# A change to a kernel

A Trainium2 kernel in Tile. Each change is traced through the code before it is run; then its result is given, and at the end why.

## The inputs

From the reference program:

~~~python
D_MODEL = 2048
BATCH = 1
SEQ = 512
DEPTH = 1
HEAD_DIM = 128
N_HEADS_A = D_MODEL // 256
N_KV_A = max(1, N_HEADS_A // 4)
N_HEADS_B = D_MODEL // 256
GRID_W = 64
NA_ROWS = 8
NA_COLS = 16
Q_BLOCK = 128
ROPE_THETA = 10000.0
ROPE_AXIS_DIM = HEAD_DIM // 2
D_FF = -(-(8 * D_MODEL) // (3 * 256)) * 256
NORM_EPS = 1e-6
IN_SPLITS = (
    N_HEADS_A * HEAD_DIM,
    N_KV_A * HEAD_DIM,
    N_KV_A * HEAD_DIM,
    N_HEADS_B * HEAD_DIM,
    N_HEADS_B * HEAD_DIM,
    N_HEADS_B * HEAD_DIM,
    D_MODEL,
    D_MODEL,
)
D_IN = sum(IN_SPLITS)
kernel_name = "hybrid_gqa_natten_gated_encoder_block"
_drawn_inputs = setup_inputs
def setup_inputs(seed: int = 0) -> dict:
    key = jax.random.key(seed)
    ks = jax.random.split(key, 20)
    f32 = jnp.float32
    D = D_MODEL
    def w(k, shape, fan_in):
        return jax.random.normal(k, shape, f32) * (fan_in ** -0.5)
    def gain(k, shape):
        return 1.0 + 0.05 * jax.random.normal(k, shape, f32)
    return {
        "x": jax.random.normal(ks[0], (BATCH, SEQ, D), f32),
        "c": jax.random.normal(ks[1], (BATCH, D), f32),
        "w_ada": w(ks[2], (DEPTH, D, 6 * D), D) * 0.5,
        "b_ada": 0.02 * jax.random.normal(ks[3], (DEPTH, 6 * D), f32),
        "norm1_w": gain(ks[4], (DEPTH, D)),
        "w_in": w(ks[5], (DEPTH, D, D_IN), D),
        "q_norm_w": gain(ks[6], (DEPTH, HEAD_DIM)),
        "k_norm_w": gain(ks[7], (DEPTH, HEAD_DIM)),
        "nat_rpb": 0.1 * jax.random.normal(ks[8], (DEPTH, N_HEADS_B, 2 * NA_ROWS - 1, 2 * NA_COLS - 1), f32),
        "w_oa": w(ks[9], (DEPTH, N_HEADS_A * HEAD_DIM, D), N_HEADS_A * HEAD_DIM),
        "w_ob": w(ks[10], (DEPTH, N_HEADS_B * HEAD_DIM, D), N_HEADS_B * HEAD_DIM),
        "w_out": w(ks[11], (DEPTH, D, D), D),
        "norm2_w": gain(ks[12], (DEPTH, D)),
        "w_ffn_gate": w(ks[13], (DEPTH, D, D_FF), D),
        "w_ffn_up": w(ks[14], (DEPTH, D, D_FF), D),
        "w_ffn_down": w(ks[15], (DEPTH, D_FF, D), D_FF),
        "final_w": gain(ks[16], (D,)),
    }
def setup_inputs(seed=0):
    import zlib
    import numpy as np
    out = dict(_drawn_inputs(seed))
    spreads = {}
    factors = {'b_ada': 3.074,
     'norm1_w': 8.0,
     'q_norm_w': 8.0,
     'k_norm_w': 8.0,
     'nat_rpb': 8.0,
     'norm2_w': 3.782}
    for name, (base, spread) in spreads.items():
        noise = np.random.default_rng([zlib.crc32(name.encode()), seed]).standard_normal(out[name].shape)
        drawn = base * np.exp(spread * noise) if base else spread * noise
        out[name] = __import__('jax').numpy.asarray(drawn.astype(out[name].dtype))
    for name, factor in factors.items():
        out[name] = (out[name] * factor).astype(out[name].dtype)
    return out
~~~

## The kernel

This version passes the check below. Parts that the changes do not touch are left out, as marked.

~~~python
import functools
import itertools
from contextlib import ExitStack
import numpy as np
import concourse.bass as bass
import concourse.tile as tile
from concourse import mybir
from concourse._compat import with_exitstack
from concourse.masks import make_identity
F32 = mybir.dt.float32
F32R = mybir.dt.float32r
AF = mybir.ActivationFunctionType
ALU = mybir.AluOpType
AX = mybir.AxisListType
P = 128
D = 2048
T = 512
NT = T // P
KT = D // P
HD = 128
GRID_W = 64
ROWS = T // GRID_W
WIN = 16
HALF = WIN // 2
DFF = 5632
FT = DFF // P
# ... lines 27 to 29 left out
QA, KA, VA, QB, KB, VB, GA, GB = 0, 1024, 1280, 1536, 2560, 3584, 4608, 6656
RPB_R, RPB_C = 2 * ROWS - 1, 2 * WIN - 1
TB_PAD = 240
TB_LEN = 945
TB_RUN = 720
# ... lines 35 to 43 left out
    col = (t % GRID_W).astype(np.float32)
# ... lines 45 to 65 left out
def encoder_block(ctx: ExitStack, tc, xp, c, vrows, w_mod, w_gmod, b_ada, w_in, q_norm_w, k_norm_w, tb,
                  w_oa, w_ob, w_out, w_gate, w_up, w_down, final_w, rope, wmask, out):
    nc = tc.nc
    V, S, G = nc.vector, nc.scalar, nc.gpsimd
    const = ctx.enter_context(tc.tile_pool(name="const", bufs=1))
    small = ctx.enter_context(tc.tile_pool(name="small", bufs=4))
# ... lines 72 to 74 left out
    wp = tc.alloc_tile_pool(name="wp", bufs=3, side="right")
    io = tc.alloc_tile_pool(name="io", bufs=3, side="right")
    wbufs = {"raw": 4, "w": 3, "pad": 0, "at": 0}
    def wtile(tag):
        at = wbufs["at"]
        return wp.tile([P, 1024 + wbufs["pad"]], F32R, tag=tag, name=tag, bufs=wbufs["w"])[:, at:at + 1024]
    dram = ctx.enter_context(tc.tile_pool(name="dram", bufs=1, space=bass.MemoryType.DRAM))
    def bank(tag):
        return ps.tile([P, 512], F32, tag=tag, name=tag, bufs={"mm": 4, "S": 2, "T": 1, "Y": 1}[tag])
# ... lines 84 to 90 left out
    def split(hi, lo, src, eng=V):
        ins = S.activation(hi, src, AF.Copy)
        if wbufs.get("pin"):
            tc.keep_in_program_order(ins)
        eng.tensor_sub(lo, src, hi)
    def pair(pool, tag, width, bufs):
        return (pool.tile([P, width], F32R, tag=tag + "h", name=tag + "h", bufs=bufs),
                pool.tile([P, width], F32R, tag=tag + "l", name=tag + "l", bufs=bufs))
    def mm3(o, lh, ll, rh, rl, start, stop, **kw):
        nc.tensor.matmul(o, lh, rh, start=start, stop=False, **kw)
        nc.tensor.matmul(o, lh, rl, start=False, stop=False, **kw)
        nc.tensor.matmul(o, ll, rh, start=False, stop=stop, **kw)
    def unit(w, k0, nk, c0, ncol, buf=()):
        pool, tag, bufs = buf or (wp, "raw", wbufs["raw"])
        raw = pool.tile([P, 1024], F32, tag=tag, name=tag, bufs=bufs)
# ... lines 106 to 108 left out
    def wsplit(w, k0, nk, c0, ncol, eng=V):
        raw, _ = unit(w, k0, nk, c0, ncol)
        hi, lo = wtile("whi"), wtile("wlo")
        split(hi[:, :nk * ncol], lo[:, :nk * ncol], raw, eng)
        v = lambda t: t[:, :nk * ncol].rearrange("p (k n) -> p k n", k=nk)
        return v(hi), v(lo)
    def raw_tile(name):
        return wp.tile([P, 1024], F32, tag="raw", name=name, bufs=wbufs["raw"])
    bg = []
    later = []
    between = []
# ... lines 120 to 122 left out
    def pump():
# ... lines 124 to 131 left out
    def form1(ws, c0, g, xs, banks, evac, eng=V):
        nk = 8 // g
        n = len(xs)
        for k0 in range(0, n, nk):
            m = min(nk, n - k0)
            for w, bs in zip(ws, banks):
                hi, lo = wsplit(w, k0, m, c0, g * P, eng)
                for kk in range(m):
                    xh, xl = xs[k0 + kk]
                    for j in range(g):
                        sl = slice(j * P, (j + 1) * P)
# ... lines 143 to 148 left out
    def form2(w, c0, xs, evac, r0=0, eng=V, tiles=range(NT), tags=("mm",) * NT):
        n = len(xs)
        banks = {i: bank(t) for i, t in zip(tiles, tags)}
        for k0 in range(0, n, 2):
            m = min(2, n - k0)
            hi, lo = wsplit(w, r0 + k0, m, c0, 512, eng)
            for kk in range(m):
                xh, xl = xs[k0 + kk]
                for i in tiles:
                    sl = slice(i * P, (i + 1) * P)
                    mm3(banks[i], xh[:, sl], xl[:, sl], hi[:, kk], lo[:, kk], k0 + kk == 0, k0 + kk == n - 1)
            step()
            pump()
        for i in tiles:
            evac(i, banks[i])
# ... lines 164 to 177 left out
    def square(src, acc):
        junk = io.tile([P, 512], F32, tag="io", name="junk")
        return S.activation(junk, src, AF.Square, accum_out=acc)
    def row_rstd(acc):
        ssq = small.tile([P, 1], F32, tag="ssq", name="ssq")
        V.reduce_sum(ssq, acc, axis=AX.X)
# ... lines 184 to 189 left out
    pin = tc.keep_in_program_order
# ... lines 191 to 200 left out
    vrow = io.tile([P, 512], F32, tag="io", name="vrow")[:112, :P]
# ... lines 202 to 224 left out
        V.tensor_scalar(b_s, b_s, 1.0, None, op0=ALU.add)
    abuf = []
    def gate_sums(g, q, acc):
        G.memset(acc, 0.0)
        col = (2 + 3 * g) * D + q * 512
        nc.sync.dma_start(acc[0:1, :], b_ada[:, col:col + 512])
        for k0 in range(0, KT, 2):
            _, r3 = unit(w_gmod, k0, 2, g * D + q * 512, 512, abuf)
            for e in range(2):
                tc.keep_in_program_order(V.scalar_tensor_tensor(
                    acc, r3[:, e], cact[:, k0 + e:k0 + e + 1], acc, op0=ALU.mult, op1=ALU.add))
            yield
    def gate_row(dst, q, acc, tag):
        hi, lo = (io.tile([P, 512], F32R, tag="io", name="ada_s") for _ in range(2))
        split(hi, lo, acc)
        y = bank(tag)
        nc.tensor.matmul(y, ones_r, hi, start=True, stop=False)
        nc.tensor.matmul(y, ones_r, lo, start=False, stop=True)
        o = io.tile([P, 512], F32, tag="io", name="ada_o")
        S.activation(o[0:1, :], y[0:1, :], AF.Copy)
        nc.sync.dma_start(dst[q], o[0:1, :])
    def gate1(q):
        acc = io.tile([P, 512], F32, tag="acc", name="acc", bufs=2)
# ... lines 248 to 252 left out
    def ada_mod(m, k, cb, to, pool, tag, bufs, mine=lambda ins: ins):
        s, b_s, nw, t, b_t = to
        y = small.tile([P, 2, 2], F32, tag="mod", name="mod")
        for j in range(2):
            r0 = (2 * m + 1 - j) * D + k * P
            for e in range(2):
                es = slice(e * 1024, (e + 1) * 1024)
                raw = pool.tile([P, 1024], F32, tag=tag, name="araw", bufs=bufs)
# ... lines 261 to 296 left out
        for _ in range(n):
# ... lines 298 to 315 left out
    def h_tile(k):
# ... lines 317 to 321 left out
        at = dict(scale=s1[:, k:k + 1], bias=t1[:, k:k + 1])
        S.activation(h[:, :T], tp, AF.Identity, **at)
        hf = io.tile([P, T], F32, tag="io", name="hf")
# ... lines 325 to 327 left out
    def kv_w(k, n):
        hi, lo = wsplit(w_in, k, n, KA, 512)
        wkv.update({k + e: (hi[:, e], lo[:, e]) for e in range(n)})
    def kv_mm(k):
        for i in range(NT):
            sl = slice(i * P, (i + 1) * P)
# ... lines 334 to 338 left out
    def block(c0, b, i, ws, ks, a0, k):
        sl = slice(i * P, (i + 1) * P)
# ... lines 341 to 346 left out
    def group_w(c0, a0, k):
        ws = {}
        for k0 in range(a0, k + 1, 2):
            m = min(2, k + 1 - k0)
            hi, lo = wsplit(w_in, k0, m, c0, 512)
# ... lines 352 to 356 left out
    kqw = [wtile(t) for t in ("whi", "wlo")]
# ... lines 358 to 360 left out
    A, B = (QA, GA), (GA + 512, GA + 1024, GA + 1536)
# ... lines 362 to 374 left out
    for m, (ks, work, sums, tiles) in enumerate(stages):
        ahead = []
        if m == 1:
            c0, a0, k = B[0], 0, 1
            ws = group_w(c0, a0, k)
# ... lines 380 to 387 left out
        for groups, a0, k in work:
            for c0 in groups:
                if m == 0:
                    ws = {0: wq} if c0 == QA else group_w(c0, a0, k)
                elif not (ahead and n == 0):
                    ws = group_w(c0, a0, k)
                for i in range(4):
# ... lines 395 to 400 left out
                    acc = accs[c0][i]
# ... lines 402 to 420 left out
    def gates(dst, base, j0, j1, eng=V):
# ... lines 422 to 431 left out
            junk = io.tile([P, 512], F32, tag="io", name="junk")[:, :HD]
            S.activation(junk, src[:, h * HD:(h + 1) * HD], AF.Square, accum_out=acc[:, h:h + 1])
    def norm_rope(src, nh, i, r, w, dst):
# ... lines 435 to 438 left out
        for h in range(nh):
            hs = slice(h * HD, (h + 1) * HD)
# ... lines 441 to 448 left out
        hi, lo = (d.rearrange("p (h t) -> p h t", h=nh)[:, :, i * P:(i + 1) * P] for d in dst)
# ... lines 450 to 453 left out
        for i, src in enumerate(srcs):
# ... lines 455 to 477 left out
    def softmax(pool, src, scale, w, bufs=2):
        mx = small.tile([P, 1], F32, tag="mx", name="mx")
        V.reduce_max(mx, src, axis=AX.X)
# ... lines 481 to 483 left out
        S.activation(e, src, AF.Exp, bias=mx, scale=scale, accum_out=sm)
        rs = small.tile([P, 1], F32, tag="rs", name="rs")
        V.reciprocal(rs, sm)
        if w == T:
            S.activation(e, e, AF.Copy, scale=rs)
        else:
            V.tensor_scalar(e, e, rs, None, op0=ALU.mult)
        return e
    def att_a(h, q, j, kv):
        kh, kl = (t[:, kv * T:(kv + 1) * T] for t in kT)
        vs = slice(kv * HD, (kv + 1) * HD)
        pts = []
        for i in range(NT):
            if i % 2 == 0:
                pts.append(pair(p_a, "pt", 2 * T, 3))
            sl = slice(j * T + i * P, j * T + (i + 1) * P)
            sc = bank("S")
            mm3(sc, q[0][:, sl], q[1][:, sl], kh, kl, True, True)
            e = softmax(p_a, sc, SCALE, T)
            tp = bank("T")
            for k in range(NT):
                nc.tensor.transpose(tp[:, k * P:(k + 1) * P], e[:, k * P:(k + 1) * P], ident)
            hi, lo = (t.rearrange("p (k q) -> p k q", k=NT)[:, :, i % 2 * P:(i % 2 + 1) * P] for t in pts[-1])
            split(hi, lo, tp.rearrange("p (k q) -> p k q", k=NT))
        yb = bank("Y")
        for n, pt in enumerate(pts):
            ys = yb[:, n * 256:(n + 1) * 256]
            for k in range(NT):
                ks = slice(k * 256, (k + 1) * 256)
                mm3(ys, vA[k][0][:, vs], vA[k][1][:, vs], pt[0][:, ks], pt[1][:, ks], k == 0, k == NT - 1)
# ... lines 514 to 516 left out
    q = pair(p_a, "q", 4 * T, 1)
    for i, r in enumerate(rstds(q1, 4)):
        between.extend((None, functools.partial(norm_rope, q1[i], 4, i, r, nw["q"], q)))
# ... lines 520 to 524 left out
    g1_d = [dram.tile([1, 512], F32, name=f"g1d{q}") for q in range(4)]
    g2_d = [dram.tile([1, 512], F32, name=f"g2d{q}") for q in range(4)]
    p_ar = tc.alloc_tile_pool(name="p_ar", bufs=1, side="right")
    abuf[:] = [p_ar, "araw", 2]
    bg.extend(ada_mod(1, k, cb, (s2, b_sc2, n2, t2, b_sh2), *abuf) for k in range(KT))
    bg.extend(gate1(q) for q in range(4))
    gates(sg_b, GB, 4, 12)
    p_b = tc.alloc_tile_pool(name="p_b", bufs=1, side="right")
    msk = p_b.tile([P, 7 * P], F32, name="msk")
    nc.sync.dma_start(msk, wmask)
    KR = [(0, 2), (0, 3), (1, 4), (2, 4)]
    MS = [3 * P, 0, 0, 5 * P]
    def bias_of(h):
        raw = p_b.tile([P, 768], F32, tag="braw", name="braw", bufs=1)[:, :TB_RUN]
        for cc in range(WIN):
            o = (WIN - 1 - cc) * RPB_R
            nc.sync.dma_start(raw[cc * ROWS:(cc + 1) * ROWS, :], tb[h * ROWS:(h + 1) * ROWS, o:o + TB_RUN])
        bm = p_b.tile([P, 7 * P], F32, tag="bm", name="bm", bufs=2)
        r3 = raw.rearrange("p (c r) -> p c r", r=RPB_R)
        for o, b0, nb in ((0, 0, 3), (3, 1, 2), (5, 0, 2)):
            sl = slice(o * P, (o + nb) * P)
            G.tensor_add(bm[:, sl].rearrange("p (c r) -> p c r", r=ROWS),
                         r3[:, b0 * WIN:(b0 + nb) * WIN, :ROWS],
                         msk[:, sl].rearrange("p (c r) -> p c r", r=ROWS))
        return bm
    def att_b(h, q, k, v, vs):
        bm = bias_of(h)
        pt = [t.rearrange("p (k q) -> p k q", k=NT) for t in pair(p_b, "pt", NT * T, 1)]
        for i in range(NT):
            sl = slice(i * P, (i + 1) * P)
            k0, k1 = KR[i]
            w = (k1 - k0) * P
            sc = bank("S")
            ks = slice(k0 * P, k1 * P)
            mm3(sc[:, :w], q[0][:, sl], q[1][:, sl], k[0][:, ks], k[1][:, ks], True, True)
            s = p_b.tile([P, 384], F32, tag="sb", name="sb", bufs=2)[:, :w]
            V.scalar_tensor_tensor(s, sc[:, :w], SCALE, bm[:, MS[i]:MS[i] + w], op0=ALU.mult, op1=ALU.add)
            e = softmax(p_b, s, 1.0, w, 3)
            tp = bank("T")
            for j in range(k1 - k0):
                nc.tensor.transpose(tp[:, j * P:(j + 1) * P], e[:, j * P:(j + 1) * P], ident)
            split(pt[0][:, k0:k1, sl], pt[1][:, k0:k1, sl], tp[:, :w].rearrange("p (k q) -> p k q", q=P))
        yb = bank("Y")
        qr = {0: (0, 2), 1: (0, 3), 2: (1, 4), 3: (2, 4)}
        for n, kk in enumerate((1, 2, 0, 3)):
            a, b = qr[kk]
            qs = slice(a * P, b * P)
            mm3(yb[:, qs], v[kk][0][:, vs], v[kk][1][:, vs], pt[0][:, kk, qs], pt[1][:, kk, qs],
                n == 0, n == NT - 1, skip_group_check=True)
        keep_y(8 + h, yb)
        pump()
    for half in range(2):
        v = [pair(p_b, "v", 512, NT) for _ in range(NT)]
        form2(w_in, VB + half * 512, hT, lambda i, b: split(*v[i], b))
        for hp in range(2):
            h0 = half * 4 + hp * 2
            qk = [pair(p_b, "qk", T, 6) for _ in range(4)]
            form1([w_in], QB + h0 * HD, 2, hT, [[bank("mm"), bank("mm")]], lambda w, j, b: split(*qk[j], b))
            form1([w_in], KB + h0 * HD, 2, hT, [[bank("mm"), bank("mm")]], lambda w, j, b: split(*qk[2 + j], b))
            for j in range(2):
                att_b(h0 + j, qk[j], qk[2 + j], v, slice((hp * 2 + j) * HD, (hp * 2 + j + 1) * HD))
    p_b.release()
    p_y = tc.alloc_tile_pool(name="p_y", bufs=1, side="right")
    yT = [pair(p_y, f"y{k}", T, 1) for k in range(KT)]
    for h in range(KT):
        yr = p_y.tile([P, T], F32, tag="yr", name="yr", bufs=2)
        nc.sync.dma_start(yr, y_d[h])
        split(*yT[h], yr)
    gates(sg_b, GB, 12, KT)
    p_cb.release()
    p_h.release()
    gpool = tc.alloc_tile_pool(name="gpool", bufs=1, side="left")
    gate = gpool.tile([P, D], F32, name="gate1")
    p_m = tc.alloc_tile_pool(name="p_m", bufs=1, side="left")
    mT = [pair(p_m, f"m{k}", T, 1) for k in range(KT)]
    def gated(src, dst):
        def evac(w, j, b):
            g = io.tile([P, T], F32, tag="io", name="g")
            nc.sync.dma_start(g, src[j])
            S.activation(g, g, AF.Sigmoid)
            o = p_y.tile([P, T], F32, tag="o", name="o", bufs=4)
            V.tensor_mul(o, g, b)
            dst.append(o)
        return evac
    for j in range(0, KT, 2):
        ma, mb = [], []
        form1([w_oa], j * P, 2, yT[:8], [[bank("mm"), bank("mm")]], gated(sg_a[j:], ma))
        form1([w_ob], j * P, 2, yT[8:], [[bank("mm"), bank("mm")]], gated(sg_b[j:], mb))
        for e in range(2):
            V.tensor_add(ma[e], ma[e], mb[e])
            split(*mT[j + e], ma[e])
    x2_d = dram.tile([P, NT, D], F32, name="x2d")
    sqp = [small.tile([P, 2, 4], F32, tag=f"sq{n}", name=f"sq{n}", bufs=1) for n in range(2)]
    sq2 = [sqp[i // 2][:, i % 2] for i in range(NT)]
    x2, n3, p_r, p_z = [], [], None, None
    def switch():
        nonlocal wp, io, p_r, p_z
        while bg:
            pump()
        p_y.release()
        abuf.clear()
        p_ar.release()
        io.release()
        wp.release()
        wp = tc.alloc_tile_pool(name="wf", bufs=1, side="right", reuse_waits="tile")
        io = tc.alloc_tile_pool(name="io2", bufs=3, side="right", reuse_waits="tile")
        wbufs.update(raw=5, w=5, pad=64)
        p_z = tc.alloc_tile_pool(name="p_z", bufs=1, side="right", reuse_waits="tile")
# ... lines 633 to 644 stand in the diff
            o = io.tile([P, 512], F32, tag="io", name="ro")
            V.tensor_mul(o, b, g[:, cs])
            eng.tensor_add(x2[i][:, cs], x2[i][:, cs], o)
            if ssq:
                square(x2[i][:, cs], ssq[i][:, cc:cc + 1])
            if keep is not None:
                nc.sync.dma_start(keep[:, i, cs], x2[i][:, cs])
        return evac
    OTHER = ("S", "S", "T", "Y")
    for cc in range(3):
        form2(w_out, cc * 512, mT, residual(cc, gate, sq2, G, x2_d), tags=OTHER if cc % 2 else ("mm",) * NT)
    ORDER = (1, 2, 3, 5, 6, 7, 4)
    HALVES = ((1,), (2, 3), (5, 6), (7, 4)), ((1,), (2, 4), (5, 6), (7, 3))
    BANK = {1: "mm", 2: "mm", 3: "mm", 5: "mm", 6: "S", 7: "S", 4: "Y"}
    def form_pool(name, side):
        return tc.alloc_tile_pool(name=name, bufs=1, side=side, reuse_waits="tile")
    def half(t, n=2):
        return t.rearrange("p (a q n) -> p a q n", q=2, n=256) if n == 2 else t.rearrange("p (q n) -> p q n", q=2)
    def split7(parts, tiles, kinds):
        d = {}
        for (src, views), (hi, lo), rs in zip(parts, tiles, kinds):
            split(hi, lo, src)
# ... lines 667 to 673 stand in the diff
            rt.append((raw, r3[:, :, :256], r3[:, :, 256:]))
        (_, b11, b12), (r1, b21, b22) = rt
        ta = wp.tile([P, 1024], F32, tag="ta", name="ta", bufs=2)
        tb = wp.tile([P, 1024], F32, tag="tb", name="tb", bufs=1)
        t1, t2_ = (half(ta)[:, a] for a in range(2))
        t3, t4 = (half(tb)[:, a] for a in range(2))
# ... lines 680 to 686 stand in the diff
        g0 = [t[:, :512].rearrange("p (q n) -> p q n", q=2) for t in hl[0]]
        return split7(((b11, (lambda t: t,)), (r1, (col(0), col(1))), (ta, (blk(0), blk(1))), (tb, (blk(0), blk(1)))),
                      [g0] + hl[1:], HALVES[0])
    def group7(wsrc, xs, order, dst):
        bk = {r: bank(BANK[r]) for r in ORDER}
        for n, s in enumerate(order):
            w = wsrc(s)
            for r in ORDER:
                (wh, wl), (xh, xl) = w[r], xs[s][r]
                for q in range(2):
                    for c in range(2):
                        o = bk[r][:, c * 256:(c + 1) * 256]
                        cs = slice(c * P, (c + 1) * P)
                        first, last = n == 0 and q == 0 and c == 0, n == len(order) - 1 and q == 1
                        mm3(o, wh[:, q, cs], wl[:, q, cs], xh[:, q], xl[:, q], first, last, skip_group_check=True)
        p = {r: b.rearrange("p (c n) -> p c n", c=2) for r, b in bk.items()}
        (d11, d12), (d21, d22) = dst
        with tc.high_priority():
            p1 = io.tile([P, 512], F32, tag="io", name="p1").rearrange("p (c n) -> p c n", c=2)
            S.activation(p1, p[1], AF.Copy)
            V.tensor_add(d11, p[2], p1)
            V.tensor_add(d21, p[6], p1)
            V.tensor_add(d12, p[5], d21)
            V.tensor_add(d12, p[3], d12)
            V.tensor_add(d21, p[7], d21)
            V.tensor_add(d22, p[5], d21)
            V.tensor_sub(d21, d21, p[4])
    SU = KT // 4
    FU = FT // 4
    turn = itertools.cycle("SST")
    blk = lambda t: t.rearrange("p (q n) -> p q n", q=2)
    hx = {s: {} for s in range(SU)}
    eo = {}
    def h2_half(s, t, e, tiles):
        eo[s, t] = e
        for a in range(2):
            tp = bank(next(turn))
            for q in range(2):
                k = 4 * s + 2 * a + q
                for i in range(2 * t, 2 * t + 2):
                    src = n3[i][:, (k - 12) * P:(k - 11) * P] if k >= 12 else x2[i][:, k * P:(k + 1) * P]
                    nc.tensor.transpose(tp[:, q * 256 + i % 2 * P:q * 256 + i % 2 * P + P], src, ident)
            for q in range(2):
                k = 4 * s + 2 * a + q
                dst, src = e[:, a * 512 + q * 256:a * 512 + (q + 1) * 256], tp[:, q * 256:(q + 1) * 256]
                if q:
                    V.tensor_scalar(dst, src, s2[:, k:k + 1], t2[:, k:k + 1], op0=ALU.mult, op1=ALU.add)
                else:
                    S.activation(dst, src, AF.Identity, scale=s2[:, k:k + 1], bias=t2[:, k:k + 1])
        for a, r, (hi, lo) in zip(range(2), ((1, 2), ("21", 4))[t], tiles):
            split(hi, lo, e[:, a * 512:(a + 1) * 512])
            hx[s][r] = (blk(hi), blk(lo))
    def normed(n):
        ssq = small.tile([P, 2], F32, tag="ssq2", name="ssq2")
        V.reduce_sum(ssq, sqp[n], axis=AX.X)
        r = rsqrt_mean(ssq, D, 2)
        for c0, c1 in ((0, 512), (512, 1536), (1536, D)):
            for j in range(2):
                i = 2 * n + j
                src = x2[i][:, c0:c1]
                dst = n3[i] if c1 == D else src
                if j:
                    S.activation(dst, src, AF.Copy, scale=r[:, j:j + 1])
                else:
                    V.tensor_scalar(dst, src, r[:, j:j + 1], None, op0=ALU.mult)
    def two(pool, tag):
        return [pool.tile([P, 512], F32R, tag=tag + t, name=tag + t) for t in "hl"]
    def last_group(pr):
        form2(w_out, 3 * 512, mT, lambda i, b: residual(3, gate, sq2, V if i % 2 else G, x2_d)(i, b), tiles=pr,
              tags=("mm", "mm") if pr[0] else ("S", "S"))
        normed(pr[0] // 2)
    def early(s):
        e = p_z.tile([P, 1024], F32, tag="ze", name="ze") if s == 0 else raw_tile("eo")
        h2_half(s, 0, e, [two(p_z, f"z{s}{a}") for a in range(2)])
    last_group((0, 1))
    wu = {}
    def w_units(s):
        wbufs["at"] = 16
        for e in range(2):
            wu[s, e] = wsplit(w_gate, 4 * s + 2 * e, 2, 0, 512)
    between.extend((None, None, None, None, lambda: early(0), None, None, lambda: (w_units(0), early(1))))
    last_group((2, 3))
    p_m.release()
    gpool.release()
    f_a = form_pool("f_a", "left")
    fb = {}
    xt2 = {(s, n): [f_a.tile([P, 1024], F32R, tag=f"x{s}{n}{t}", name=f"x{s}{n}{t}") for t in "hl"]
           for s in range(SU - 1) for n in (2, 3) if (s, n) != (2, 3)}
    def s_forms(s):
        e0, e1 = eo.pop((s, 0)), eo.pop((s, 1))
        a11, a12, a21, a22 = e0[:, :512], e0[:, 512:], e1[:, :512], e1[:, 512:]
        sa = wp.tile([P, 1024], F32, tag="ta", name="sa", bufs=2)
        sb = wp.tile([P, 1024], F32, tag="tb", name="sb", bufs=1)
        V.tensor_add(sa[:, :512], a21, a22)
        V.tensor_sub(sa[:, 512:], sa[:, :512], a11)
        G.tensor_sub(sb[:, :512], a11, a21)
        G.tensor_sub(sb[:, 512:], a12, sa[:, 512:])
        for n, src, rs in ((2, sa, (5, 6)), (3, sb, (7, 3))):
            if (s, n) not in xt2:
                xt2[s, n] = [(f_a if s < SU - 1 else fb[0]).tile([P, 1024], F32R, tag=f"x{s}{n}{t}", name=f"x{s}{n}{t}")
                             for t in "hl"]
            hi, lo = xt2[s, n]
            split(hi, lo, src)
            for j, r in enumerate(rs):
                hx[s][r] = (blk(hi[:, j * 512:(j + 1) * 512]), blk(lo[:, j * 512:(j + 1) * 512]))
    banks = [bank("mm") for _ in range(4)]
    def classical(s, t, part=(0, 1)):
        for f2 in part:
            for e in range(2):
                hi, lo = wu[s, e]
                xh, xl = hx[s][((1, 2), ("21", 4))[t][e]]
                for q in range(2):
                    for f in (2 * f2, 2 * f2 + 1):
                        fs = slice(f * P, (f + 1) * P)
                        first, last = (s, e, q, t) == (0, 0, 0, 0), (s, e, q) == (SU - 1, 1, 1)
                        mm3(banks[f][:, t * 256:(t + 1) * 256], hi[:, q, fs], lo[:, q, fs], xh[:, q], xl[:, q],
                            first, last, skip_group_check=True)
    def p21(s):
        if s < 2:
            t = f_a.tile([P, 1024], F32R, tag=f"x23{'hl'[s]}", name=f"p21{s}")
            return t[:, :512], t[:, 512:]
        at, wbufs["at"] = wbufs["at"], 0
        t = [wtile(t)[:, :512] for t in ("whi", "wlo")]
        wbufs["at"] = at
        return t
    def second(s):
        b = two(f_a, f"x{s}b") if s < SU - 1 else fb[1]
        h2_half(s, 1, raw_tile("eo"), [p21(s), b])
    def both(s):
        h2_half(s, 0, raw_tile("eo"), [two(f_a, f"x{s}{a}") for a in range(2)])
        if s == SU - 1:
            t = p_z.tile([P, 1024], F32R, tag="ze", name="z3")
            fb[1] = t[:, :512], t[:, 512:]
        second(s)
    w_units(1)
    classical(0, 0)
    classical(1, 0, (0,))
    second(0)
    classical(1, 0, (1,))
    second(1)
    classical(0, 1)
    s_forms(0)
    both(2)
    classical(1, 1)
    s_forms(1)
    w_units(2)
    both(3)
    p_r.release()
    fb[0] = form_pool("f_b", "right")
    classical(2, 0)
    classical(2, 1)
    w_units(3)
    classical(3, 0)
    classical(3, 1)
    s_forms(2)
    s_forms(3)
    ff_d = [dram.tile([P, 2048], F32, name=f"ffd{n}") for n in range(FU)]
    c_p = form_pool("c", "right")
# ... lines 845 to 863 stand in the diff
        for w in (w_gate, w_up):
            wbufs["at"] = next(offsets)
            c, v = c_tile()
            cs.append(c)
            if n == 0 and w is w_gate:
                for f in range(4):
# ... lines 870 to 878 stand in the diff
        if n < FU - 1:
# ... lines 880 to 974 stand in the diff
            b = bank("mm")
# ... lines 976 to 984 stand in the diff
                S.activation(col(cc), col(cc), AF.Copy, scale=r)
            else:
                V.tensor_scalar(col(cc), col(cc), r, None, op0=ALU.mult)
        for e in range(2):
            (nc.scalar if e else nc.sync).dma_start(out[i * P:(i + 1) * P, e * 1024:(e + 1) * 1024], y[e])
    p_fl.release()
    p_f.release()
    p_c.release()
    io.release()
    wp.release()
def kernel(x, c, w_ada, b_ada, norm1_w, w_in, q_norm_w, k_norm_w, nat_rpb, w_oa, w_ob, w_out, norm2_w,
           w_ffn_gate, w_ffn_up, w_ffn_down, final_w):
    import concourse.bacc as bacc
    from concourse.bass_utils import run_bass_kernel_spmd
    f = np.ascontiguousarray
    nh = nat_rpb.shape[1]
    flat = np.asarray(nat_rpb)[0].transpose(0, 2, 1).reshape(nh, -1)
    tb = np.zeros((nh, ROWS, TB_LEN), nat_rpb.dtype)
    for r in range(ROWS):
        tb[:, r, TB_PAD - 7 + r:TB_PAD - 7 + r + RPB_R * RPB_C] = flat
    tb = tb.reshape(nh * ROWS, TB_LEN)
    sh1, sc1, gm1, sh2, sc2, gm2 = np.split(np.asarray(w_ada[0]), 6, axis=1)
    b = np.asarray(b_ada)
    vrows = np.concatenate([np.asarray(a).reshape(-1, P) for a in (c, norm1_w, norm2_w, b[:, 0:2 * D], b[:, 3 * D:5 * D])])
    arrays = {
        "xp": token_order(np.asarray(x)[0]), "c": f(c), "vrows": vrows, "w_mod": f(np.concatenate([m.T for m in (sh1, sc1, sh2, sc2)])), "w_gmod": f(np.concatenate([gm1, gm2], axis=1)),
        "b_ada": f(b_ada),
        "w_in": f(w_in[0]), "q_norm_w": f(q_norm_w), "k_norm_w": f(k_norm_w), "tb": tb,
        "w_oa": f(w_oa[0]), "w_ob": f(w_ob[0]), "w_out": f(w_out[0]),
        "w_gate": f(w_ffn_gate[0]), "w_up": f(w_ffn_up[0]), "w_down": f(w_ffn_down[0]), "final_w": f(final_w),
        "rope": rope_tables(), "wmask": window_masks(),
    }
    nc = bacc.Bacc("TRN2", target_bir_lowering=False, num_devices=1, dynamic_dma_scratch_size=1024)
    aps = {n: nc.dram_tensor(f"in_{n}", a.shape, mybir.dt.from_np(a.dtype), kind="ExternalInput").ap()
           for n, a in arrays.items()}
    out = nc.dram_tensor("out_0", (T, D), F32, kind="ExternalOutput").ap()
    with tile.TileContext(nc) as tc:
        encoder_block(tc, **aps, out=out)
    r = run_bass_kernel_spmd(nc, [{f"in_{n}": a for n, a in arrays.items()}], core_ids=[0])
    return grid_order(np.asarray(r.results[0]["out_0"]))[None]
~~~

## The check

Each version is built for the chip and then run in the instruction-level simulator with its race detector on. The run must end, and the outputs must be finite and agree with the reference within bounds. A version can fail by a data race, a semaphore race, a deadlock, NaN or inf, wrong values, a read of memory that it has not written, or a refusal by the build. The simulator fills memory that was never written with NaN and refuses most reads of bytes that still belong to an earlier tile. Tile gives a tile its slot at its first write; tiles of one tag take their slots in the order in which the code first writes them, while other ready work may be reordered; a deadlock over slots is found when the kernel is built. The race detector takes semaphore waits and drains, with what follows from them, as order. Queue order serves between TensorE's matmuls and transposes, except in the row-tile case below; on another engine it does not order a compute instruction's write after an earlier compute instruction's read, whatever the distance. It also counts as data races, when nothing orders them, two engines on one PSUM bank and 32-partition quadrant, reads included; two matmuls from different row tiles of one tiling mode into one bank and quadrant; and two Pool instructions in which different Q7 cores both read or both write the same 16 partitions, the cores being counted from each operand's start partition. A wait on an engine's compute instruction covers its earlier compute instructions. Most reads of SBUF or PSUM bytes last written under another tensor's name are refused, padding included.

## Change 1, to the kernel above

~~~diff
--- before.py
+++ after.py
@@ -633,12 +633,27 @@
         p_r = tc.alloc_tile_pool(name="p_r", bufs=1, side="right", reuse_waits="tile")
         x2.extend(p_r.tile([P, D], F32, tag=f"x{i}", name=f"x{i}") for i in range(NT))
         n3.extend(p_r.tile([P, 512], F32, tag=f"n{i}", name=f"n{i}") for i in range(NT))
+        bg.append(gate2())
     def load_x():
         rows(gate, g1_d)
         for i in range(NT):
             nc.sync.dma_start(x2[i], xp[i * P:(i + 1) * P, :])
     between.extend((None, switch))
     between.extend((load_x,))
+    between.extend((pump,) * 12)
+    def gate2():
+        abuf[:] = [wp, "ta", 2]
+        acc = wp.tile([P, 1024], F32, tag="tb", name="acc2", bufs=1)
+        acc = [acc[:, e * 512:(e + 1) * 512] for e in range(2)]
+        for q in range(4):
+            for n, _ in enumerate(gate_sums(1, q, acc[q % 2])):
+                if q and n == 2:
+                    gate_row(g2_d, q - 1, acc[(q - 1) % 2], "mm" if q < 3 else "Y")
+                yield
+        yield
+        yield
+        gate_row(g2_d, 3, acc[1], "Y")
+        yield
     def residual(cc, g, ssq, eng, keep=None):
         cs = slice(cc * 512, (cc + 1) * 512)
         def evac(i, b):
@@ -667,7 +682,7 @@
             for r, v in zip(rs, views):
                 d[r] = (v(hi), v(lo))
         return d
-    def wforms(w, k0, c0):
+    def wforms(w, k0, c0, plus=False):
         rt = []
         for a in range(2):
             raw, r3 = unit(w, k0 + 2 * a, 2, c0, 512)
@@ -680,7 +695,7 @@
         V.tensor_sub(t1, b12, b11)
         V.tensor_sub(t2_, b22, t1)
         V.tensor_sub(t3, b22, b12)
-        V.tensor_sub(t4, t2_, b21)
+        V.tensor_sub(t4, *((b21, t2_) if plus else (t2_, b21)))
         hl = [[wtile(t) for t in ("whi", "wlo")] for _ in range(4)]
         col = lambda e: lambda t: t.rearrange("p (q n) -> p q n", q=2)[:, :, e * 256:(e + 1) * 256]
         blk = lambda e: lambda t: half(t)[:, e]
@@ -845,19 +860,47 @@
     def c_tile():
         c = c_p.tile([P, 2048], F32, tag="c", name="c", bufs=3)
         return c, c.rearrange("p (a t q n) -> p a t q n", a=2, t=2, q=2)
-    pair0 = []
-    def first_pair(s):
-        if s == SU - 1:
-            wbufs["at"] = 0
-            raw = raw_tile("ffr")
-            nc.sync.dma_start(raw, ff_d[0][:, :1024])
-            pair0.extend((wtile("whi"), wtile("wlo")))
-            split(*pair0, raw)
+    xs_d = {}
+    pieces = []
+    def x_forms(n, get):
+        def out(j, *srcs):
+            at, wbufs["at"] = wbufs["at"], 0
+            hl = [wtile(t)[:, :512 * len(srcs)] for t in ("whi", "wlo")]
+            wbufs["at"] = at
+            for m, src in enumerate(srcs):
+                split(*(t[:, m * 512:(m + 1) * 512] for t in hl), src)
+            xs_d[n, j] = [dram.tile([P, 512 * len(srcs)], F32R, name=f"xs{n}{j}{t}") for t in "hl"]
+            for d, t in zip(xs_d[n, j], hl):
+                nc.sync.dma_start(d, t)
+        a11, a21, a12, a22 = (get()[:, m * 512:(m + 1) * 512] for m in range(4))
+        out(0, a11, a12)
+        yield
+        out(1, a22)
+        V.tensor_add(a22, a21, a22)
+        V.tensor_sub(a21, a11, a21)
+        yield
+        V.tensor_sub(a11, a22, a11)
+        out(2, a22, a11)
+        yield
+        V.tensor_sub(a12, a12, a11)
+        out(3, a21, a12)
+        yield
+    def piece():
+        while pieces:
+            try:
+                return next(pieces[0])
+            except StopIteration:
+                pieces.pop(0)
     def gated_out(n, cs):
         for a in range(2):
             sl = slice(a * 1024, (a + 1) * 1024)
             V.tensor_mul(cs[1][:, sl], cs[1][:, sl], cs[0][:, sl])
-        nc.sync.dma_start(ff_d[n], cs[1])
+        if n in UNITS[0][1:]:
+            pieces.append(x_forms(n, lambda: cs[1]))
+        else:
+            nc.sync.dma_start(ff_d[n], cs[1])
+    UNITS = (0, 1, 2, 3, 4), (5, 6, 7, 8, 9)
+    PLAIN = 0, 5, 8
     offsets = itertools.cycle((13, 19, 22, 16))
     for n in range(FU):
         cs = []
@@ -870,9 +913,7 @@
                     S.activation(v[:, f // 2, :, f % 2], banks[f].rearrange("p (t n) -> p t n", t=2), AF.Silu)
                 continue
             dst = (v[:, 0, 0], v[:, 1, 0]), (v[:, 0, 1], v[:, 1, 1])
-            src = lambda s: wforms(w, 4 * s, n * 512)
-            if n == FU - 1 and w is w_up:
-                src = lambda s: (wforms(w, 4 * s, n * 512), first_pair(s))[0]
+            src = lambda s: (wforms(w, 4 * s, n * 512), s % 2 and piece())[0]
             group7(src, hx, range(SU), dst)
             if w is w_gate:
                 S.activation(c, c, AF.Silu)
@@ -880,95 +921,189 @@
             gated_out(n, cs)
     f_a.release()
     p_f = form_pool("p_f", "left")
-    p_c = p_fl = g2 = None
+    p_fl = p_c = None
     last_c = cs
+    slots = {}
+    def add_slot(pool, n, pad, widths):
+        if pad:
+            pool.tile([P, pad], F32, name=f"pad{n}")
+        slots[n] = [[functools.partial(pool.tile, [P, w], tag=f"s{n}{j}{t}") for t in "hl"] for j, w in enumerate(widths)]
+        for j in slots[n]:
+            for t in j:
+                t(dtype=F32R, name=t.keywords["tag"])
+    S_SLOT = 1024, 512, 1024, 1024
+    def in_slot(n, j, dtype=F32R, name=None):
+        return [t(dtype=dtype, name=name or t.keywords["tag"]) for t in slots[n][j]]
     def end_gate():
-        nonlocal x2, g2, p_c, p_fl
+        nonlocal p_c, p_fl
         gated_out(FU - 1, last_c)
         c_p.release()
         fb[0].release()
         p_z.release()
         p_c = form_pool("p_c", "right")
-        x2 = [p_c.tile([P, D], F32, name=f"xr{i}") for i in range(NT)]
-        g2 = p_c.tile([P, D], F32, name="g2")
         p_fl = form_pool("p_fl", "left")
-        abuf[:] = [wp, "ta", 2]
-        acc = wp.tile([P, 1024], F32, tag="tb", name="acc2", bufs=1)
-        acc2.extend(acc[:, q % 2 * 512:(q % 2 + 1) * 512] for q in range(4))
-        bg.extend(gate_sums(1, q, acc2[q]) for q in range(4))
-    acc2 = []
-    def gate2(q):
-        gate_row(g2_d, q, acc2[q], "mm")
-        nc.sync.dma_start(g2[:, q * 512:(q + 1) * 512], g2_d[q].partition_broadcast(P).rearrange("p o d -> p (o d)"))
-    def merge(c, i):
-        cs = slice(c * 1024, (c + 1) * 1024)
-        t = wp.tile([P, 1024], F32, tag="ta", name="xs", bufs=2)
-        nc.sync.dma_start(t, x2_d[:, i, cs])
-        V.tensor_mul(x2[i][:, cs], x2[i][:, cs], g2[:, cs])
-        V.tensor_add(x2[i][:, cs], x2[i][:, cs], t)
-    class Tokens:
-        def __init__(self, t):
-            self.t = t
-        def __getitem__(self, ix):
-            t, c = divmod(ix[1].start // P, 2)
-            return self.t[:, t, c * P:(c + 1) * P]
-    class FF:
-        def __init__(self, u0, n):
-            self.u0, self.n, self.pairs = u0, n, {}
-        def __len__(self):
-            return 4 * self.n
-        def pair(self, j):
-            if j not in self.pairs and j == self.u0 == 0:
-                self.pairs[0] = pair0
-            if j not in self.pairs:
-                n, a = divmod(j, 2)
-                raw = raw_tile("ffr")
-                nc.sync.dma_start(raw, ff_d[self.u0 + n][:, a * 1024:(a + 1) * 1024])
-                pool, tag = (p_f, f"f{j}") if j < 9 and self.n > 1 else (p_fl, f"l{j}")
-                hl = [pool.tile([P, 1024], F32R, tag=tag + t, name=tag + t) for t in "hl"]
-                split(*hl, raw)
-                self.pairs[j] = hl
-            return self.pairs[j]
-        def __getitem__(self, k):
-            j, q = divmod(k, 2)
-            return tuple(Tokens(half(t)[:, :, q]) for t in self.pair(j))
+    def cd_tile():
+        return p_c.tile([P, 2048], F32, tag="cd", name="cd", bufs=1)
+    class Unit:
+        def __init__(self, n, slot):
+            self.n, self.slot, self.x = n, slot, None
+        def load(self):
+            if self.n in PLAIN:
+                self.x = []
+                for a in range(2):
+                    raw = raw_tile("ffr")
+                    nc.sync.dma_start(raw, ff_d[self.n][:, a * 1024:(a + 1) * 1024])
+                    hl = in_slot(self.slot, a if self.slot == 0 else 2 * a)
+                    split(*hl, raw)
+                    self.x.append([t.rearrange("p (t q n) -> p t q n", t=2, q=2) for t in hl])
+            else:
+                self.x = {}
+                for j, rs in enumerate(((1, 2), (4,), (5, 6), (7, 3))):
+                    hl = in_slot(self.slot, j)
+                    for t, d in zip(hl, xs_d[self.n, j]):
+                        nc.sync.dma_start(t, d)
+                    for m, r in enumerate(rs):
+                        self.x[r] = [blk(t[:, m * 512:(m + 1) * 512]) for t in hl]
+        def matmuls(self, cg, bk, begun, last):
+            cols = cg * 512
+            if self.n in PLAIN:
+                ws = [wsplit(w_down, 4 * self.n + 2 * a, 2, cols, 512) for a in range(2)]
+                for t, e, r in ((0, 0, 2), (0, 1, 3), (1, 1, "T"), (1, 0, 4)):
+                    for a, q, c in itertools.product(range(2), repeat=3):
+                        x = [v[:, t, q, c * P:(c + 1) * P] for v in self.x[a]]
+                        w = [v[:, q, e * 256:(e + 1) * 256] for v in ws[a]]
+                        mm3(bk[r][:, c * 256:(c + 1) * 256], *x, *w, r not in begun, r == "T" and last[r] is self and a == q == 1,
+                            skip_group_check=True)
+                        begun.add(r)
+            else:
+                w = wforms(w_down, 4 * self.n, cols, True)
+                for r in ORDER:
+                    for q, c in itertools.product(range(2), repeat=2):
+                        x = [v[:, q, c * P:(c + 1) * P] for v in self.x[r]]
+                        mm3(bk[r][:, c * 256:(c + 1) * 256], *x, *(v[:, q] for v in w[r]), r not in begun,
+                            last[r] is self and q == 1, skip_group_check=True)
+                        begun.add(r)
+    def down_group(units, cg, dst, after):
+        bk = {r: bank(BANK[r]) for r in ORDER}
+        bk["T"] = bank("T")
+        begun = set()
+        last = {r: units[-1] for r in ORDER}
+        last["T"] = [u for u in units if u.n in PLAIN][-1]
+        for m, u in enumerate(units):
+            if u.x is None:
+                u.load()
+            u.matmuls(cg, bk, begun, last)
+            after(m)
+        p = {r: b.rearrange("p (c n) -> p c n", c=2) for r, b in bk.items()}
+        with tc.high_priority():
+            c = dst()
+            cv = c.rearrange("p (i n) -> p i n", i=NT)
+            (d11, d12), (d21, d22) = ([cv[:, 2 * t:2 * t + 2, e * 256:(e + 1) * 256] for e in range(2)] for t in range(2))
+            p1 = io.tile([P, 512], F32, tag="io", name="p1").rearrange("p (c n) -> p c n", c=2)
+            S.activation(p1, p[1], AF.Copy)
+            V.tensor_add(d11, p[2], p1)
+            V.tensor_add(d21, p[6], p1)
+            V.tensor_add(d12, p[5], d21)
+            V.tensor_add(d12, p[3], d12)
+            V.tensor_add(d21, p[7], d21)
+            V.tensor_add(d22, p[5], d21)
+            V.tensor_add(d22, p["T"], d22)
+            V.tensor_add(d21, p[4], d21)
+        return c
+    part_d = [dram.tile([P, 2048], F32, name=f"part{q}") for q in range(4)]
+    x3_d = [dram.tile([P, 2048], F32, name=f"x3{q}") for q in range(3)]
+    add_slot(p_f, 0, 13, (1024, 1024))
+    add_slot(p_f, 1, 6, S_SLOT)
+    add_slot(p_f, 2, 3, S_SLOT)
+    units = [Unit(n, m) for m, n in enumerate(UNITS[0])]
+    def first_unit(m):
+        if m == 0:
+            end_gate()
+            add_slot(p_fl, 3, 58, S_SLOT)
+            add_slot(p_fl, 4, 3, S_SLOT)
+    def next_forms(n):
+        def get():
+            c = cd_tile()
+            nc.sync.dma_start(c, ff_d[n])
+            return c
+        pieces.append(x_forms(n, get))
+    wbufs["at"] = 0
+    forms = iter(n for n in UNITS[1] if n not in PLAIN)
+    for cg in range(4):
+        if cg:
+            next_forms(next(forms))
+        c = down_group(units, cg, cd_tile, (lambda m: (m > 0 and piece(), m == 2 and piece())) if cg else first_unit)
+        nc.sync.dma_start(part_d[cg], c)
+    units = [Unit(n, (0, 1, 2, 3, 4)[m]) for m, n in enumerate(UNITS[1])]
     f0 = 40
     wl = {}
-    fw = []
-    def last_w(j):
+    fw, g2, xl10 = [], [], []
+    x3 = {}
+    def last_w(j, slot, part):
         cc, k = divmod(j, 2)
         raw, _ = unit(w_down, f0 + 2 * k, 2, cc * 512, 512)
-        wl[cc, k] = [p_f.tile([P, 1024], F32R, tag=f"f{j}{t}", name=f"lw{j}{t}") for t in "hl"]
+        wl[cc, k] = in_slot(slot, part)
         split(*wl[cc, k], raw)
+    def last_x():
+        for a in range(2):
+            raw = raw_tile("ffr")
+            nc.sync.dma_start(raw, ff_d[FU - 1][:, a * 1024:(a + 1) * 1024])
+            hl = in_slot(0, a)
+            split(*hl, raw)
+            xl10.append([t.rearrange("p (t q n) -> p t q n", t=2, q=2) for t in hl])
+    def g2_load():
+        for j, w in enumerate(in_slot(3, 3, F32)):
+            for e in range(2):
+                q = 2 * j + e
+                nc.sync.dma_start(w[:, e * 512:(e + 1) * 512], g2_d[q].partition_broadcast(P).rearrange("p o d -> p (o d)"))
+                g2.append(w[:, e * 512:(e + 1) * 512])
     def load_fw():
-        for j, t in enumerate("hl"):
-            w = p_f.tile([P, 1024], F32, tag=f"f8{t}", name=f"fw{j}")
+        for j, w in enumerate(in_slot(4, 0, F32)):
             nc.sync.dma_start(w, final_w[j * 1024:(j + 1) * 1024].partition_broadcast(P))
-            fw.append(w)
-    def pin(on):
-        wbufs["pin"] = on
-    chunks = [FF(0, 5), FF(5, 5), FF(10, 1)]
-    hooks = {
-        (0, 0): {1: end_gate, 3: lambda: pin(False)},
-        (0, 1): {2: lambda: gate2(0), 9: lambda: gate2(1)},
-        (0, 3): {1: lambda: gate2(2), 2: lambda: chunks[1].pair(0), 4: lambda: chunks[1].pair(1), 6: lambda: gate2(3)},
-        (1, 0): {1 + 2 * i: functools.partial(merge, 0, i) for i in range(NT)},
-        (1, 1): {1 + 2 * i: functools.partial(merge, 1, i) for i in range(NT)},
-        (1, 2): {1: lambda: chunks[2].pair(0), 3: lambda: chunks[2].pair(1)},
-        (1, 3): {1 + j: functools.partial(last_w, j) for j in range(8)} | {9: load_fw},
-    }
-    pin(True)
-    for n, xs in enumerate(chunks[:2]):
-        for cc in range(4):
-            between.extend(hooks.get((n, cc), {}).get(u) for u in range(10))
-            cs = slice(cc * 512, (cc + 1) * 512)
-            first = lambda i, b: S.activation(x2[i][:, cs], b, AF.Copy)
-            tags = OTHER if cc % 2 else ("mm",) * NT if n or cc else ("T", "mm", "mm", "mm")
-            form2(w_down, cc * 512, xs, first if n == 0 else residual(cc, g2, None, G), r0=20 * n, tags=tags)
-    xs = [chunks[2][k] for k in range(4)]
+            fw.extend((w[:, :512], w[:, 512:]))
+    def x3_load(keys, places):
+        for (i, cc), t in zip(keys, places):
+            x3[i, cc] = t
+            nc.sync.dma_start(t, x3_d[cc][:, i * 512:(i + 1) * 512])
+    quarters = lambda ts: [t[:, e * 512:(e + 1) * 512] for t in ts for e in range(2)]
+    x3_keys = [(i, cc) for i in range(NT) for cc in range(3)]
+    def freed(m):
+        if m == 0:
+            last_x()
+        elif m in (1, 2):
+            for j, part in enumerate((0, 2, 3)):
+                last_w(3 * (m - 1) + j, m, part)
+            x3_load(x3_keys[2 * (m - 1):2 * m], in_slot(m, 1, F32))
+        elif m == 3:
+            for j, part in enumerate((0, 2)):
+                last_w(6 + j, 3, part)
+            x3_load(x3_keys[4:6], in_slot(3, 1, F32))
+    for cg in range(4):
+        if cg == 1:
+            g2_load()
+        c = down_group(units, cg, cd_tile, freed if cg == 3 else lambda m: None)
+        if cg == 0:
+            gq = io.tile([P, 512], F32, tag="io", name="gq")
+            nc.sync.dma_start(gq, g2_d[0].partition_broadcast(P).rearrange("p o d -> p (o d)"))
+        else:
+            gq = g2[cg]
+        for h in range(2):
+            hs = slice(h * 1024, (h + 1) * 1024)
+            c2 = c[:, hs].rearrange("p (i n) -> p i n", i=2)
+            ra, rx = raw_tile("ra"), raw_tile("rx")
+            nc.sync.dma_start(ra, part_d[cg][:, hs])
+            nc.sync.dma_start(rx.rearrange("p (i n) -> p i n", i=2), x2_d[:, 2 * h:2 * h + 2, cg * 512:(cg + 1) * 512])
+            V.tensor_add(c[:, hs], c[:, hs], ra)
+            V.tensor_mul(c2, c2, gq.unsqueeze(1).to_broadcast([P, 2, 512]))
+            (G if cg < 3 else V).tensor_add(c[:, hs], c[:, hs], rx)
+        if cg < 3:
+            nc.sync.dma_start(x3_d[cg], c)
+    load_fw()
+    x3_load(x3_keys[6:], quarters(in_slot(4, 2, F32)) + quarters(in_slot(4, 3, F32)))
+    x3.update({(i, 3): c[:, i * 512:(i + 1) * 512] for i in range(NT)})
     sq3 = [small.tile([P, 4], F32, tag=f"sq3{i}", name=f"sq3{i}", bufs=1) for i in range(NT)]
     for i in range(NT):
-        sl = slice(i * P, (i + 1) * P)
+        t, ts = i // 2, slice(i % 2 * P, (i % 2 + 1) * P)
         y = [raw_tile("yo") for _ in range(2)]
         col = lambda cc: y[cc // 2][:, cc % 2 * 512:(cc % 2 + 1) * 512]
         for cc in range(4):
@@ -976,9 +1111,12 @@
             for k in range(4):
                 hi, lo = wl[cc, k // 2]
                 ks = slice(k % 2 * 512, (k % 2 + 1) * 512)
-                mm3(b, xs[k][0][:, sl], xs[k][1][:, sl], hi[:, ks], lo[:, ks], k == 0, k == 3)
-            residual(cc, g2, sq3, V)(i, b)
-            V.tensor_mul(col(cc), x2[i][:, cc * 512:(cc + 1) * 512], fw[cc // 2][:, cc % 2 * 512:(cc % 2 + 1) * 512])
+                mm3(b, *(v[:, t, k % 2, ts] for v in xl10[k // 2]), hi[:, ks], lo[:, ks], k == 0, k == 3)
+            o = io.tile([P, 512], F32, tag="io", name="ro")
+            V.tensor_mul(o, b, g2[cc])
+            V.tensor_add(x3[i, cc], x3[i, cc], o)
+            square(x3[i, cc], sq3[i][:, cc:cc + 1])
+            V.tensor_mul(col(cc), x3[i, cc], fw[cc])
         r = row_rstd(sq3[i])
         for cc in range(4):
             if cc % 2:
~~~

### Trace

1. Hunks in diff order.
- `switch` appends `gate2()` to `bg`. `between` gains 12 `pump` entries. `gate2` uses tags `ta` and `tb` in `wp`, `io` tiles, and PSUM tags "mm" and "Y".
- `wforms` gains `plus`, which flips the sign of `t4`.
- `x_forms` replaces `first_pair`. It uses `whi`/`wlo` tiles and DRAM tiles `xs{n}{j}`. `pieces` and `piece()` drive it, and `gated_out` queues it for units 1 to 4.
- The up/gate loop calls `piece()` after odd `s`.
- The down projection becomes `down_group` over slot tiles `s{n}{j}{h|l}`, a `cd` tile (bufs=1), the banks of `ORDER` plus "T", and DRAM tiles `part` and `x3`.
- The tail reads `x3`, `g2`, `fw` and `xl10`.

2. How many trips does `gate2` take? Each `gate_sums` yields 8 times, so four give 32, and three bare yields make 35. `form2` over `KT`=16 has 8 units. `switch` sits second in `between`. On the visible reading, unit 1 makes the first call, unit 2 the second, units 3 to 14 make two each, and units 15 to 23 make one each: 2+24+9=35. The generator's work therefore ends in unit 23, and `tb` is free before `s_forms`. The bodies of `step` and `pump` are left out, so the count rests on one item and one `next` per call.

3. Where does the first `gate_row` fall? q=1, n=2 is call 11. Calls 9 and 10 belong to unit 6, so call 11 falls in unit 7, after the last matmuls of cc=0 and before `evac`. All four "mm" banks are then held, and `y = bank("mm")` needs one back. A bank comes back through `V.tensor_mul(o, b, g[:, cs])`, where `o` is an `io` tile. In code order the `io` tag has `hi`, `lo`, `ada_o`, then `ro`. `ada_o` is first written from `y`, and `ro` may only be first written after it. On this count that closes a cycle: y, bank 0, ro, ada_o, y. It depends on the hidden `step`/`pump` lines by one unit, so it stays a possible finding.

4. Does `gate2` read anything unwritten? `G.memset(acc, 0.0)` covers the 512 columns, the DMA then fills row 0, and `split` follows. `gate_row` writes all of `y`'s 512 columns and reads row 0. The `g2_d` tiles are written before `g2_load`. These reads are covered.

5. `plus` gives `t4 = b21 - t2_`, used with `V.tensor_add(d21, p[4], d21)` in place of the subtraction. Both signs flip together, so the product term agrees. Both operands are SBUF fp32, legal for Vector.

6. `x_forms` in the gating phase. The key line is `a11, a21, a12, a22 = (get()[:, m * 512:(m + 1) * 512] for m in range(4))`. The generator expression evaluates `get()` once per element, four times in all. For units 1 to 4, `get` is `lambda: cs[1]`, with `cs` a parameter of `gated_out`, so all four calls return the same tile. The slices are 0:512, 512:1024, 1024:1536 and 1536:2048. With layout `(a t q n)`, these are a0t0, a0t1, a1t0, a1t1, matching names 11, 21, 12, 22. This use is sound.

7. Are those pieces drained? Each takes four working `next` calls. For n≥1, each `group7` runs s=0..3 and calls `piece()` twice, and there are two groups per n, so four calls per n. Unit 1's pieces run during n=2, and so on; unit 4's run during n=5. The three `c` buffers hold that life. The queue is empty before the down phase apart from the ended generator, which `pieces.pop(0)` removes.

8. `x_forms` in the down phase. `next_forms(6)` is queued before cg=1. Its `get` does `c = cd_tile()` and `nc.sync.dma_start(c, ff_d[n])`, and `cd_tile` is `p_c.tile([P, 2048], F32, tag="cd", name="cd", bufs=1)`. Is it called once or four times? By the line in step 6 it is called four times, creating tiles C0 (a11), C1 (a21), C2 (a12) and C3 (a22), each with its own load, on one slot.

9. Following the slot: C0 takes it when its load writes it, after the cg=0 result is stored to `part_d[0]`. C1's load needs C0 released, which comes after C0's last access. C0 is accessed by `split` in `out(0, a11, a12)`, then by `V.tensor_sub(a21, a11, a21)` in the second piece and `V.tensor_sub(a11, a22, a11)` in the third. The subtraction into a21 reads C1's data, so it must follow C1's load. C1's load waits for C0's release, and that release waits for the subtraction. The cycle contains no timing choice.

10. Could the calls never happen? At cg=1 the hook is `m > 0 and piece()`, with an extra `piece()` at m==2. Calls come at m=1, 2, 2, 3 and 4, five in all. The first enters `x_forms(6, get)` and the second and third reach both subtractions. n=6 is first in `forms` because 5 and 8 are in `PLAIN`. The cycle is therefore traced into the program. The same would recur for 7 and 9.

11. Could Tile merge the four tiles, or give more slots? Four separate `tile()` calls with one tag and `bufs=1` share one slot in turn, and each is written under its own allocation. Nothing printed widens it.

12. Remaining places. `begun` marks each bank's first matmul once, so start clears a bank only once; "T" is begun by unit 0 or 5 and stopped at the last plain unit. In the final reconstruction each Vector instruction has one PSUM input. The broadcast `gq.unsqueeze(1)` is an SBUF read. G's `c += rx` reads SBUF only. The pads are never written or read. `g2[cg]` is filled at cg=1 before use. The SBUF total cannot be formed from the printed lines.

13. Weighing: the `cd` cycle is certain on every schedule and is found when the build allocates slots. The unit-7 `io`/"mm" cycle, if the hidden helpers are as read, is also a deadlock. A space refusal cannot be excluded but nothing printed shows one. The forecast is a deadlock at build, from four `cd` tiles on one slot.

Verdict before the run: it deadlocks (chance of passing: 4 in 100).

### Result

The version was refused by the build.

~~~text
ValueError: only gpsimd can initiate dmas that cast (dtypes that differ, or float32r to float32r), but attempted to cast in_=AP(tensor=Tile(name='whi_12833', shape=VecI64([128, 1088]), dtype=dt.float32r, base_partition=0, manual_sbuf_range=None, manual_base_name=None, donated_from=None), offset=0, ap=[[1088, 128], [1, 1024]], const_val=None, runtime_checks=(), dep_tracking_offset=None) to out=AP(tensor=Tile(name='xs10h_12839', shape=VecI64([128, 1024]), dtype=dt.float32r, base_partition=0, manual_sbuf_range=None, manual_base_name=None, donated_from=None), offset=0, ap=[[1024, 128], [1, 1024]], const_val=None, runtime_checks=(), dep_tracking_offset=None)
  line 916, in <lambda>: src = lambda s: (wforms(w, 4 * s, n * 512), s % 2 and piece())[0]
  line 891, in piece: return next(pieces[0])
  line 876, in x_forms: out(0, a11, a12)
  line 874, in out: nc.sync.dma_start(d, t)
~~~

## Trying a fix

The message refuses a float32r-to-float32r DMA on `nc.sync`: source `whi_12833`, 1088 wide (1024 plus pad 64), read over 1024 columns; destination `xs10h`, so unit 1, part 0, high half. `out(0, a11, a12)` splits into `wtile` tiles and stores them to F32R DRAM tiles. The trace passed over these dtypes. The Trainium skill leaves casting DMAs to GpSimd, any float32r destination included. The load in `Unit.load`, DRAM to `in_slot` tiles, has the same slip. A repair needs plain F32 on both sides: store the sums unsplit and split after loading, as the `PLAIN` path does; this adds no Pool DMA. Two further faults, from the trace, are mended: step 8's four `get()` calls, and step 3's `gate_row`, whose unit likely rests on unprinted lines.

~~~diff
--- before.py
+++ after.py
@@ -648,5 +648,5 @@
         for q in range(4):
             for n, _ in enumerate(gate_sums(1, q, acc[q % 2])):
-                if q and n == 2:
+                if q and n == 4:
                     gate_row(g2_d, q - 1, acc[(q - 1) % 2], "mm" if q < 3 else "Y")
                 yield
@@ -865,13 +865,9 @@
     def x_forms(n, get):
         def out(j, *srcs):
-            at, wbufs["at"] = wbufs["at"], 0
-            hl = [wtile(t)[:, :512 * len(srcs)] for t in ("whi", "wlo")]
-            wbufs["at"] = at
+            xs_d[n, j] = dram.tile([P, 512 * len(srcs)], F32, name=f"xs{n}{j}")
             for m, src in enumerate(srcs):
-                split(*(t[:, m * 512:(m + 1) * 512] for t in hl), src)
-            xs_d[n, j] = [dram.tile([P, 512 * len(srcs)], F32R, name=f"xs{n}{j}{t}") for t in "hl"]
-            for d, t in zip(xs_d[n, j], hl):
-                nc.sync.dma_start(d, t)
-        a11, a21, a12, a22 = (get()[:, m * 512:(m + 1) * 512] for m in range(4))
+                nc.sync.dma_start(xs_d[n, j][:, m * 512:(m + 1) * 512], src)
+        whole = get()
+        a11, a21, a12, a22 = (whole[:, m * 512:(m + 1) * 512] for m in range(4))
         out(0, a11, a12)
         yield
@@ -961,6 +957,7 @@
                 for j, rs in enumerate(((1, 2), (4,), (5, 6), (7, 3))):
                     hl = in_slot(self.slot, j)
-                    for t, d in zip(hl, xs_d[self.n, j]):
-                        nc.sync.dma_start(t, d)
+                    raw = raw_tile("xsr")[:, :512 * len(rs)]
+                    nc.sync.dma_start(raw, xs_d[self.n, j])
+                    split(*hl, raw)
                     for m, r in enumerate(rs):
                         self.x[r] = [blk(t[:, m * 512:(m + 1) * 512]) for t in hl]
~~~

Every transfer of the forms is now F32 to F32, so the refusal goes. One `cd` tile serves all four quarters, and its pieces end before the group's result needs the slot. With `n == 4` the row's bank request falls at call 13, likely in unit 8, when no open group holds "mm". New: the loads share the five `raw` slots and are split as they land. SBUF space and slot order in the new down phase remain unproved, since the build never reached them. Chance of passing: 57 in 100.

The patched version passed the check.

The run confirms the F32 transfers; the patched version was not run on a chip. The patch cures the fault, but gives up storing split halves: `Unit.load` splits instead, through `raw` slots. The hunks for `get()` and `n == 4` were not tested alone; the latter guesses at left-out lines. "A repair needs plain F32 on both sides" is false: gpsimd may cast. "Two further faults" is too strong: step 3 said "a possible finding".

## Why change 1 failed

The deciding rule is the build's own, and the Trainium skill's DMA page has it too: casting belongs to GpSimd's software descriptors, and since a float32r source is read as float32, a float32r destination always casts. Before the change the stored results stayed F32: `ff_d` was loaded into a `raw_tile` and only then split into F32R tiles on chip.

For `get()`, the rule is that the element part of a generator expression runs once per element, so with `cd_tile` in `get` four tiles in use together would share one slot.

On a chip. The build refuses this version, so no program exists and nothing reaches a chip.

The trace in hindsight. Step 12 is where the check belonged. It tested Vector and G operands but no DMA dtype, and steps 6 and 7 followed the pieces without opening `nc.sync.dma_start(d, t)`. The trace nowhere asked whether equal dtypes on both sides make a plain copy.

Step 7 even placed unit 1's pieces in the n = 2 pass, long before any `cd` tile, so this DMA is traced before the fault of steps 8 to 10. Step 10's "The cycle is therefore traced into the program" and step 13's forecast of a deadlock were therefore wrong for this version: the refusal comes while the code is being traced, before any slot is given.

That second fault, `get()` evaluated four times on a `bufs=1` tag, is borne out by the code but was never run by itself; the patched version calls `get()` once. The possible cycle of step 3 is also not run: the patched version moves that `gate_row` later, and the printed lines do not settle whether it had to.

To carry over. When a change adds a DMA, check both dtypes and the issuing engine of each new `dma_start`: only gpsimd may issue one that casts. A float32r source is read as float32, so a float32r destination counts as a cast even from float32r.
